# A change to a kernel

A Trainium2 kernel in raw Bass. Each change is traced through the code before it is run; then its result is given, and at the end why.

## The inputs

From the reference program:

~~~python
D_MODEL = 1024
BATCH = 1
SEQ = 512
DEPTH = 1
CHUNK = 64
EPS = 1e-6
RWKV_HEAD = 64
RWKV_HEADS = 8
RWKV_WIDTH = RWKV_HEADS * RWKV_HEAD
DECAY_LORA = 64
ICLR_LORA = 64
GATE_LORA = 128
GN_EPS = 64e-5
MLSTM_HEADS = 4
MLSTM_DK = 64
MLSTM_DV = 128
MLSTM_QK = MLSTM_HEADS * MLSTM_DK
MLSTM_WIDTH = MLSTM_HEADS * MLSTM_DV
CONV_WIDTH = 4
GATE_SOFTCAP = 15.0
MIX_WIDTH = RWKV_WIDTH + MLSTM_WIDTH
RWKV_COLS = 3 * RWKV_WIDTH + DECAY_LORA + ICLR_LORA + GATE_LORA
MLSTM_COLS = 2 * MLSTM_QK + 2 * MLSTM_WIDTH + 2 * MLSTM_HEADS
IN_COLS = RWKV_COLS + MLSTM_COLS
N_GROUPS = 4
EXPERTS_PER_GROUP = 8
N_EXPERTS = N_GROUPS * EXPERTS_PER_GROUP
TOP_K = 2
D_EXPERT = 256
D_CONV = D_MODEL
CONV_WIDTH_2 = 31
SSM_EXPAND = 2
D_INNER = SSM_EXPAND * D_MODEL
HEAD_DIM = 64
N_SSM_HEADS = D_INNER // HEAD_DIM
D_STATE = 128
SSM_CONV_WIDTH = 4
D_XBC = D_INNER + 2 * N_GROUPS * D_STATE
D_FF = ((8 * D_MODEL // 3 + 255) // 256) * 256
NORM_EPS = 1e-6
LN_EPS = 1e-5
def setup_inputs(seed=0):
    out = dict(first_inputs(seed))
    for name, value in second_inputs(seed + 1).items():
        if name != "x":
            out[name + "_2"] = value
    return out
def setup_inputs(seed=0):
    import zlib
    import numpy as np
    out = dict(_drawn_inputs(seed))
    spreads = {}
    factors = {'ada_b': 4.462,
     'mix_norm_w': 7.935,
     'rwkv_w_up': 22.04,
     'rwkv_k_k': 200.0,
     'rwkv_k_a': 4.494,
     'rwkv_gn_w': 64.0,
     'rwkv_gn_b': 200.0,
     'mlstm_conv_b': 200.0,
     'mlstm_i_b': 64.0,
     'mlstm_hn_w': 64.0,
     'ffn_norm_w': 31.816,
     'moe_b_group': 64.0,
     'moe_b_router': 64.0,
     'b_ada_mix_2': 5.571,
     'conv_dw_b_2': 8.0,
     'conv_ln_w_2': 3.976,
     'conv_ln_b_2': 35.732,
     'ssm_conv_b_2': 8.0,
     'd_skip_2': 8.0,
     'ssm_norm_w_2': 3.068,
     'b_ada_ffn_2': 4.781,
     'rwkv_w0': 8.0,
     'mlstm_conv_w': 8.0,
     'mlstm_f_b': 8.0}
    for name, (base, spread) in spreads.items():
        noise = np.random.default_rng([zlib.crc32(name.encode()), seed]).standard_normal(out[name].shape)
        drawn = base * np.exp(spread * noise) if base else spread * noise
        out[name] = __import__('jax').numpy.asarray(drawn.astype(out[name].dtype))
    for name, factor in factors.items():
        out[name] = (out[name] * factor).astype(out[name].dtype)
    return out
~~~

## The kernel

This version passes the check below. Parts that the changes do not touch are left out, as marked.

~~~python
from contextlib import ExitStack
import numpy as np
import concourse.bass as bass
from concourse import mybir
ALU = mybir.AluOpType
ACT = mybir.ActivationFunctionType
F32 = mybir.dt.float32
F32R = mybir.dt.float32r
AX = mybir.AxisListType
P = 128
T = 512
D = 1024
KD = D // P
TT = T // P
RING = 6
MORE = 18
UNIT = 8 * P
PAD = 4
TP = T + PAD
RW = 4
R_TILES = 14
M_TILES = 12
C64 = 64
DECAY = float(np.exp(-0.5))
MH = 4
CAP = 15.0
NE = 32
PAIRS = NE // 2
PAIR_UNITS = 12
MOE_FIRST = 34
MOE_UNITS = PAIRS * PAIR_UNITS
CAP_E = 64
NG = 4
EG = 8
F_TILES = 22
TAPS = 31
# ... lines 37 to 48 left out
COL, NCOL = {}, 0
for _name, _n in COLUMNS:
    COL[_name] = NCOL
# ... lines 52 to 63 left out
SMA, NSMA = {}, 0
# ... lines 65 to 67 left out
MODS = 96
MOD_EARLY = 16
MOD_ARENA = 32
# ... lines 71 to 76 stand in the diff
    "moe_w0": ("v_turned", 4),
    "dt_done": ("moe_w0", 256),
    "moe_w1": ("gate_cols_done", 1),
# ... lines 80 to 110 left out
    "seg_exp": ("m_std", 4),
    "exp_acs": ("r_lora", 2),
    "group_square": ("rate", 4),
# ... lines 114 to 120 stand in the diff
    "y_last": ("m_proj", 12),
    "bonus_b": ("r_proj", 14),
    "c_3_landed": ("columns_landed", 16),
    "mod_landed_out": ("consts_landed", 16),
# ... lines 125 to 181 left out
    "h_tok": ("gn_std", 4),
    "logits": ("w_t", 4),
    "group_arg": ("bv", 8),
# ... lines 185 to 190 stand in the diff
    "ffn_hi": ("ssm_hi", 16),
    "ffn_lo": ("ssm_lo", 16),
    "x_kept": ("h_stored0", 32),
# ... lines 194 to 212 left out
class Steps:
    def __init__(self, engine, semaphore):
        self.engine, self.semaphore, self.count = engine, semaphore, 0
    def mark(self, instruction):
        instruction.then_inc(self.semaphore, 1)
        self.count += 1
    def wait(self):
        self.engine.wait_ge(self.semaphore, self.count)
def two_block_program(nc, x_d, w_d, mod_w_d, c_d, col_d, con_d, sma_d, lora_d, combine_d, h_d, y_d, table_d, x_kept_d, out_d):
    with ExitStack() as ctx:
        signals = {}
        def S(name):
            while name in GOES_ON:
                name = GOES_ON[name][0]
            if name not in signals:
                signals[name] = ctx.enter_context(nc.semaphore(name))
            return signals[name]
        def at_count(name, n):
            semaphore = S(name)
            while name in GOES_ON:
                name, before = GOES_ON[name]
                n = n + before
            return semaphore, n
# ... lines 236 to 239 left out
        def halves(name, over, offset, *shape):
            return nc.alloc_sbuf_tensor_at(name, [P, *shape], F32R, offset=base[over] + 4 * offset)
        ring = sb("ring", [P, RING, UNIT])
        xT = sb("xT", [P, KD, T])
        hT = sb("hT", [P, KD, T])
        col = sb("col", [P, NCOL])
        con = sb("con", [P, NCON])
        sma = sb("sma", [P, NSMA])
        mod = sb("mod", [P, 96])
        late = sb("late", [P, 3, D])
        rstd = sb("rstd", [P, 2, T])
        gain = sb("gain", [P, 8])
# ... lines 252 to 256 left out
        AW = 29920
        arena = sb("arena", [P, AW])
        bank = [ctx.enter_context(nc.psum_tensor(f"bank{b}", [P, T], F32)) for b in range(8)]
        def area(offset, *shape):
            n = int(np.prod(shape))
            assert offset + n <= AW, (offset, n)
            v = arena[:, offset:offset + n]
            if len(shape) == 2:
                v = v.rearrange("p (a b) -> p a b", a=shape[0])
            if len(shape) == 3:
                v = v.rearrange("p (a b c) -> p a b c", a=shape[0], b=shape[1])
            return v
        def column(name, i=0, rows=P):
            return col[0:rows, COL[name] + i:COL[name] + i + 1]
        def constant(name, i=0, n=P, rows=P):
            return con[0:rows, CON[name] + i * n:CON[name] + i * n + n]
        def row_to_all(row, rows, lo=0):
# ... lines 274 to 278 left out
        ident, ones, head_ones = constant("ident"), constant("ones"), constant("head_ones")
# ... lines 280 to 282 left out
        silu_c = late[:, 0, :]
        LATE_SLOTS = [(0, late[:, 1, :], 128), (1, late[:, 2, :], 256), ("_a", arena[:, 0:D], 0), ("_b", arena[:, D:2 * D], 0)]
        OUT_SLOTS = [(0, late[:, 1, :], 224), (1, late[:, 2, :], 352), ("_out", arena[:, 8192:8192 + D], 0)]
        lora_up, g_up = late[:, 1, 0:512], late[:, 1, 512:D]
        router_b = sma[:, SMA["router_b"]:SMA["router_b"] + 36]
        hi_ring_1 = [halves("hi_ring_1a", "arena", 23656, UNIT), halves("hi_ring_1b", "arena", 27752, UNIT)]
        hi_ring_2 = halves("hi_ring_2", "arena", AW - 2 * UNIT, 2, UNIT)
# ... lines 290 to 297 stand in the diff
        ring_r = halves("lo_ring", "ring", 0, RING, UNIT)
        hT_r = halves("h_lo", "hT", 0, KD, T)
        mix_h_hi_r = halves("mix_h_hi", "xT", 0, KD, T)
        dt_lo_r = halves("dt_lo", "sma", SMA["dt"], 8, 32)
        dt_hi_r = ctx.enter_context(nc.sbuf_tensor("dt_hi", [P, 8, 32], F32R))
        m_proj = area(0, M_TILES, TP)
        r_proj = area(6192, R_TILES, TP)
# ... lines 305 to 315 left out
        m_small = area(29336, 64)
        mod_ring = area(19560, MOD_RING, D)
        y_mlstm = area(2064, 4, T)
        def x_in(t, lo=0, n=T):
            return r_proj[:, t, PAD + lo:PAD + lo + n]
        at = {}
# ... lines 322 to 328 left out
        def m_rows(row, lo=0, n=T):
# ... lines 330 to 578 left out
        silu_c2 = area(5152, D)
# ... lines 580 to 693 left out
            def beside(s):
                if s in (0, 2, 4, 6):
                    pairs("rp", s // 2, r_f)
                elif s >= 8:
                    i = (s - 8) // 4
                    turn(i + 1, (kk, b_in, k_f)[i], s % 4)
# ... lines 700 to 948 left out
                    dve.tensor_tensor(into[0].rearrange("p (h t) -> p h t", h=8), bank[at[(kind, q)]][:, :].rearrange("p (h t) -> p h t", h=8), m, ALU.mult).then_inc(S("pairs"), 1)
                else:
                    dve.tensor_tensor(four(into[0]), out[:, 0, :, :], m, ALU.mult)
                    dve.tensor_tensor(four(into[1]), out[:, 1, :, :], m, ALU.mult).then_inc(S("pairs"), 1)
# ... lines 953 to 1048 left out
        first, second = area(7656, TT, EG), area(7696, TT, EG)
        tiny = area(7736, 12 * TT)
        combine = area(7796, TT, NE)
# ... lines 1052 to 1256 left out
            dve.tensor_tensor(combine[:, :, :], picked[:, :, :], rank[:, :, :], ALU.add).then_inc(S("combine"), 1)
# ... lines 1258 to 1401 left out
        def dve_sparse(dve):
# ... lines 1403 to 1405 left out
            def weigh(p, par, stored):
                weight = table_w[:, 2 * p + 1:2 * p + 2] if isinstance(p, int) else table_w[:, bass.ds(p * 2 + 1, 1)]
# ... lines 1408 to 1453 left out
        SH = 8
        y_ssm = area(0, 16, T)
        conv_sig = area(8192, 2, T)
        conv_y = area(9280, KD, T)
# ... lines 1458 to 1488 left out
        DT, DTW, ACS = range(3)
        def ssm_col(which, tt, g):
            c = (which * TT + tt) * NE + SH * g
            return ssm_cols[:, c:c + SH]
        def channel(g, i):
# ... lines 1494 to 1500 stand in the diff
                    i = u // 2
                    if u % 2 == 0:
                        project(("conv_a", g, i), ("conv_y", 2 * (g * TAPS + TAPS - 1) + i + 1), h_tiles, None, None, 6 + i)
                    else:
                        project(("conv_b", g, i), ("conv_gate", 2 * g + i + 1), h_tiles, None, None)
# ... lines 1506 to 1557 left out
            def diag(g, j):
# ... lines 1559 to 1561 left out
                for tt in range(TT):
                    for o in range(2):
                        h = 2 * j + o
                        last = mm(out[64 * o:64 * o + 64, tt * P:tt * P + P], x_dt[:, tt, h * 64:h * 64 + 64], seg[(2 * n + o) % 4][:, tt * P:tt * P + P])
                        if tt == TT - 1:
# ... lines 1567 to 1580 stand in the diff
            for which, row in ((DT, row_dt), (DTW, row_dtw), (ACS, row_acs)):
                for tt in range(TT):
                    c = (which * TT + tt) * NE
                    mm(out[:, c:c + NE], row[0:NE, tt * P:tt * P + P], ident[0:NE, 0:NE])
            mm(out[:, 3 * P:4 * P], ones[0:NE, :], last_rows[0:NE, :]).then_inc(S("ssm_cols_done"), 1)
# ... lines 1586 to 1663 left out
            for n in range(KD):
                project(("g_ssm", n), ("sig", KD + n + 1), h_tiles, None, None)
                project(("ssm_out", n), ("merge_ssm", n + 1), ssm_tiles, "ssm_lo", list(range(1, 17)) if n == 0 else None)
# ... lines 1667 to 1675 stand in the diff
                    ready[0] += 1
            def after(*key):
                upper_through(at[("unit",) + key] + 1)
                act.wait_ge(*at_count("unit_done", at[("unit",) + key]))
# ... lines 1680 to 1722 left out
            def decays(g, j):
# ... lines 1724 to 1726 left out
                for o in range(2):
# ... lines 1728 to 1731 left out
                    for tt in range(TT):
                        last = act.activation(seg[m % 4][:, tt * P:tt * P + P], bank[at[("acs", m)]][:, tt * P:tt * P + P], ACT.Exp,
                                              bias=ssm_col(ACS, tt, g)[:, m % SH:m % SH + 1], scale=-1.0)
# ... lines 1735 to 1852 left out
        def dve_mix2(dve, steps, modulate, mod_bias):
# ... lines 1854 to 1874 left out
                            dve.scalar_tensor_tensor(conv_y[:, k, back:T], u[:, 0:T - back], w, conv_y[:, k, back:T], ALU.mult, ALU.add).then_inc(S("conv_y"), 1)
# ... lines 1876 to 1952 left out
            dve.tensor_copy(ident_r[:, :], ident).then_inc(S("later"), 1)
# ... lines 1954 to 1969 left out
            dve.tensor_tensor(row_dtw[0:NE, :], row_tmp[0:NE, :], row_dt[0:NE, :], ALU.mult).then_inc(S("rows"), 1)
# ... lines 1971 to 2062 left out
            dve.wait_ge(*at_count("mod", 5))
            for n in range(KD):
                dve.wait_ge(*at_count("unit_done", at[("unit", "w_out2", n)]))
                dve.scalar_tensor_tensor(xT[:, n, :], bank[at[("w_out2", n)]][:, :], mod[:, G_2 + n:G_2 + n + 1], xT[:, n, :],
                                         ALU.mult, ALU.add).then_inc(S("x_mix2"), 1)
        ffn_act = area(0, F_TILES, T)
        ffn_silu = area(11264, 2, T)
# ... lines 2070 to 2084 stand in the diff
                act.activation(ffn_hi_r[:, n, :], ffn_act[:, n, :], ACT.Copy).then_inc(S("ffn_hi"), 1)
            for n in range(F_TILES):
                act.wait_ge(*at_count("unit_done", at[("unit", "ffn_gate", n)]))
                if n >= 2:
                    act.wait_ge(*at_count("ffn_act", n - 1))
                act.activation(ffn_silu[:, n % 2, :], bank[at[("ffn_gate", n)]][:, :], ACT.Silu).then_inc(S("ffn_silu"), 1)
# ... lines 2091 to 2093 left out
        def dve_ffn2(dve, steps):
            def lower(n):
                dve.wait_ge(*at_count("ffn_hi", n + 1))
                dve.tensor_tensor(ffn_act_r[:, n, :], ffn_act[:, n, :], ffn_hi_r[:, n, :].bitcast(F32), ALU.subtract).then_inc(S("ffn_lo"), 1)
# ... lines 2098 to 2100 left out
                dve.tensor_tensor(ffn_act[:, n, :], ffn_silu[:, n % 2, :], bank[at[("ffn_up", n)]][:, :], ALU.mult).then_inc(S("ffn_act"), 1)
# ... lines 2102 to 2104 left out
            for n in range(KD):
                dve.wait_ge(*at_count("unit_done", at[("unit", "ffn_down", n)]))
                dve.scalar_tensor_tensor(xT[:, n, :], bank[at[("ffn_down", n)]][:, :], mod[:, G_3 + n:G_3 + n + 1], xT[:, n, :],
                                         ALU.mult, ALU.add).then_inc(S("x_ffn2"), 1)
        def act_square(act, name, k):
            act.activation(hT[:, k, :], xT[:, k, :], ACT.Square).then_inc(S(name + "_square"), 1)
        def act_std(act, name):
            act.wait_ge(*at_count(name + "_sum", 1))
            act.activation(rstd[:, 0, :], bank[at[(name, "sum")]][:, :], ACT.Sqrt, bias=column("eps_norm"), scale=1 / D).then_inc(S(name + "_std"), 1)
        def act_shift(act, name, shift):
# ... lines 2115 to 2121 stand in the diff
            dve.wait_ge(*at_count(name + "_std", 1))
            steps.mark(dve.reciprocal(rstd[:, 1, :], rstd[:, 0, :]))
            steps.wait()
            for k in range(KD):
                g = gain[:, k:k + 1] if scale is not None else column(weight, k)
# ... lines 2127 to 2146 stand in the diff
            def lower(u, done):
# ... lines 2148 to 2164 stand in the diff
                hi, w = hi_unit(u), ring[:, u % RING, :]
                pool.tensor_tensor(hi, w, column("zero").broadcast_to([P, UNIT]), ALU.add).then_inc(S("split_hi"), 1)
                pool.wait_ge(*at_count("split_hi", done))
                pool.tensor_tensor(ring_r[:, u % RING, :], w, hi.bitcast(F32), ALU.subtract).then_inc(S("split"), 1)
# ... lines 2169 to 2178 stand in the diff
            pool.wait_ge(*at_count("gates_hi", 1))
            pool.tensor_tensor(gates_lo_r[:, :, :], gates_w, gates_hi_r[:, :, :].bitcast(F32), ALU.subtract).then_inc(S("gates_lo"), 1)
# ... lines 2181 to 2187 stand in the diff
            def mm(out, lhsT, rhs, start=True, stop=True):
                return pe.matmul(out, lhsT, rhs, start=start, stop=stop, skip_group_check=True)
            def flip(out, x):
                return pe.matmul(out, x, ident, start=True, stop=True, is_transpose=True, skip_group_check=True)
            rotation = [8]
            def take(key, freed_by, b=None):
                if b is None:
                    b = turn[0] % rotation[0]
                    turn[0] = (b + 1) % rotation[0]
                if freed[b] is not None:
                    pe.wait_ge(*at_count(*freed[b]))
                freed[b] = freed_by
                at[key] = b
                return bank[b]
            def project_split(key, freed_by, rhs, ready, counts, b=None):
                out = None
                n = len(rhs)
                for u in range(-(-n // 8)):
                    w_hi, w_lo = (w.rearrange("p (k n) -> p k n", k=8) for w in (
                        hi_unit(unit[0]), ring_r[:, unit[0] % RING, :]))
                    unit[0] += 1
                    pe.wait_ge(*at_count("split", unit[0] - unsplit[0]))
                    if out is None:
                        out = take(key, freed_by, b)
                    for k in range(min(8, n - 8 * u)):
                        i = 8 * u + k
                        if counts:
                            pe.wait_ge(*(at_count(ready, counts[i]) if isinstance(counts[i], int) else at_count(*counts[i])))
                        hi, lo = rhs[i]
                        mm(out[:, :], w_hi[:, k, :], hi, i == 0, False)
                        mm(out[:, :], w_lo[:, k, :], hi, False, False)
# ... lines 2219 to 2237 stand in the diff
                for k in range(KD):
                    w_hi, w_lo = (w[:, k, 4 * i:4 * i + 4] for w in (gates_hi_r, gates_lo_r))
                    hi, lo = h_tiles[k]
                    mm(out[0:MH, :], w_hi, hi, k == 0, False)
# ... lines 2242 to 2261 left out
            r_tiles(11, 12, 13)
            pe_rwkv(pe, mm, flip, take)
# ... lines 2264 to 2282 stand in the diff
                if i < MOD_ARENA:
                    slot, into = i % MOD_RING, mod_ring[:, i % MOD_RING, :]
                    if i >= MOD_RING:
                        sp.wait_ge(*at_count("mod_used", i - MOD_RING + 1))
                elif i < MOD_LATE:
                    slot, into = 1, late[:, 2, :]
                    sp.wait_ge(*at_count("mod_used", i))
                elif i < MOD_OUT:
                    slot, into, _ = LATE_SLOTS[(i - MOD_LATE) % 4]
                    sp.wait_ge(*at_count("mod_used", max(MOD_LATE, i - 3)))
                else:
# ... lines 2294 to 2329 stand in the diff
            for i in range(MOD_ARENA + 5, MOD_LATE):
                load_mod(i)
# ... lines 2332 to 2335 left out
            sp.dma_start(silu_c2, c_d[1:2, :].broadcast_to([P, D])).then_inc(S("c_2_landed"), 16)
            sp.dma_start(x_flat, x_d).then_inc(S("x_landed"), 16)
# ... lines 2338 to 2393 left out
            with sp.Fori(out_units // RING + 9, rounds) as i:
                for u in range(RING):
                    sp.wait_ge(*at_count("unit_done", (i - 1) * RING + u + 1))
                    sp.dma_start(ring[:, u, :], w_d[i * RING + u]).then_inc(S(f"landed{u}"), 16)
            for u in range(total % RING):
                sp.wait_ge(*at_count("unit_done", (rounds - 1) * RING + u + 1))
                sp.dma_start(ring[:, u, :], w_d[rounds * RING + u]).then_inc(S(f"landed{u}"), 16)
            for k in range(KD):
                sp.wait_ge(*at_count("norm_out2_h", k + 1))
                sp.dma_start(out_d[:, k * T:k * T + T], hT[:, k, :]).then_inc(S("stored"), 16)
            sp.wait_ge(*at_count("stored", 16 * KD))
        @block.scalar
        def _(act):
# ... lines 2407 to 2424 stand in the diff
            act.wait_ge(*at_count("pads", 2))
            def r_tile(t):
                if M_TILES + t + 2 < in_units:
                    act_upper(act, M_TILES + t + 2)
                act.wait_ge(*at_count("unit_done", at[("unit", "r", t)]))
                act.activation(x_in(t), bank[at[("r", t)]][:, :], ACT.Copy).then_inc(S("r_proj"), 1)
# ... lines 2431 to 2453 left out
            act_shift(act, "norm_ffn", SH_F)
            act_moe(act, steps)
            for k in range(KD):
# ... lines 2457 to 2462 stand in the diff
                act_square(act, "norm_mix2", k)
            act_std(act, "norm_mix2")
# ... lines 2465 to 2473 left out
            for k in range(KD):
                act.wait_ge(*at_count("x_ffn2", k + 1))
                act_square(act, "norm_out2", k)
            act_std(act, "norm_out2")
# ... lines 2478 to 2486 stand in the diff
                        slot, landed, w = i % MOD_RING, 16 * (i // MOD_RING + 1), mod_ring[:, i % MOD_RING, :]
                    elif i < MOD_LATE:
                        slot, landed, w = 1, 16 * (MOD_ARENA // MOD_RING + i - MOD_ARENA + 1), late[:, 2, :]
                    elif i < MOD_OUT:
                        slot, w, before = LATE_SLOTS[(i - MOD_LATE) % 4]
                        landed = before + 16 * ((i - MOD_LATE) // 4 + 1)
                    else:
                        slot, w, before = OUT_SLOTS[(i - MOD_OUT) % 3]
                        landed = before + 16 * ((i - MOD_OUT) // 3 + 1)
# ... lines 2496 to 2513 stand in the diff
            dve_q_head(dve)
            dve_gate_cols(dve)
# ... lines 2516 to 2532 left out
            for t in range(11, R_TILES):
                dve_shift(dve, t)
                if t < 13:
                    modulate(27 + t, 28 + t)
# ... lines 2537 to 2543 stand in the diff
                                         ALU.mult, ALU.add).then_inc(S("x_mix"), 1)
                modulate(MOD_LATE + 3 * n, MOD_LATE + 3 * n + 3)
            mod_bias(MOD_LATE, MOD_OUT)
            dve.wait_ge(*at_count("mod", 4))
            dve_norm(dve, steps, "norm_ffn", "ffn_norm_w", SC_F)
            dve_moe(dve, steps)
# ... lines 2550 to 2570 stand in the diff
            pool_moe(pool)
            pool.wait_ge(*at_count("smalls_landed", 32))
            pool.tensor_tensor(dt_hi_r[:, :, :], dt_w, column("zero").rearrange("p (a b) -> p a b", a=1).broadcast_to([P, KD, 32]), ALU.add).then_inc(S("dt_hi"), 1)
# ... lines 2574 to 2580 stand in the diff
    kt = k // P
    units = -(-kt // 8)
# ... lines 2583 to 2669 left out
    rows = lambda w: w.reshape(KD, P, -1).transpose(1, 0, 2).reshape(P, -1)
# ... lines 2671 to 2695 left out
    combine = nc.dram_tensor("combine_dram", (NE, T), F32, kind="Internal").ap()
# ... lines 2697 to 2704 left out
~~~

## The check

Each version is built for the chip and then run in the instruction-level simulator with its race detector on. The run must end, and the outputs must be finite and agree with the reference within bounds. A version can fail by a data race, a semaphore race, a deadlock, NaN or inf, wrong values, a read of memory that it has not written, or a refusal by the build. The simulator fills memory that was never written with NaN and refuses most reads of bytes that still belong to an earlier tile.

## Change 1, to the kernel above

~~~diff
--- before.py
+++ after.py
@@ -71,6 +71,7 @@
 MOD_LATE = 40
 MOD_OUT = 64
 MOD_RING = 4
+FIRST = 6
 SH_M, SC_M, G_M, SH_F, SC_F, G_F = (8 * i for i in range(6))
 SH_2, SC_2, G_2, SH_3, SC_3, G_3 = (48 + 8 * i for i in range(6))
 GOES_ON = {
@@ -114,7 +115,7 @@
     "group_mean": ("r_a", 4),
     "group_gain": ("m_state", 3),
     "ln_log": ("smalls_landed", 32),
-    "later": ("x_landed", 32),
+    "later": ("x_landed", 80),
     "mod_landed_a": ("pads", 2),
     "mod_landed_b": ("gates_done", 2),
     "gn_scaled": ("gate_bias", 2),
@@ -185,6 +186,8 @@
     "second_arg": ("u", 8),
     "assigned": ("sa", 16),
     "totals": ("r_state_sum", 7),
+    "combine": ("split_first", 6),
+    "table_clear": ("ones", 1),
     "moe_up": ("y_raw", 8),
     "sparse_act": ("gn_centred", 4),
     "norm_ffn2_hi": ("norm_mix2_hi", 8),
@@ -290,8 +293,25 @@
         SPLIT_1 = M_TILES + R_TILES + KD
         IN_UNITS = 14 * NG
         MIX_UNITS = IN_UNITS + 2 * KD
+        MIX_FIRST = MOE_FIRST + MOE_UNITS
+        FFN_FIRST = MIX_FIRST + MIX_UNITS + 4 * KD
+        hi_start_2 = halves("hi_start_2", "arena", 22616, 2, UNIT)
+        hi_late = halves("hi_late", "late", D, UNIT)
+        hi_ffn = [hi_late[:, :], hi_ring_2[:, FFN_FIRST % 2, :], hi_ring_2[:, 1 - FFN_FIRST % 2, :]]
         def hi_unit(u):
-            return hi_ring_1[u % 2][:, :] if u < SPLIT_1 else hi_ring_2[:, u % 2, :]
+            if u < SPLIT_1:
+                return hi_ring_1[u % 2][:, :]
+            if u < MIX_FIRST + 2:
+                return hi_start_2[:, u - MIX_FIRST, :]
+            if u < FFN_FIRST:
+                return hi_ring_2[:, u % 2, :]
+            return hi_ffn[(u - FFN_FIRST) % 3]
+        first_w = area(6192, FIRST, UNIT)
+        first_lo_r = halves("first_lo", "arena", 6192, FIRST, UNIT)
+        first_hi_r = halves("first_hi", "arena", 13416, FIRST, UNIT)
+        early_ones = area(6192 + FIRST * UNIT, P)
+        def mod_column(i):
+            return i if i >= MOD_EARLY else (SC_M if i % 2 == 0 else SH_M) + i // 2
         in_h_hi_r = halves("in_h_hi", "xT", 0, KD, T)
         gates_lo_r = halves("gates_lo", "sma", SMA["gates"], 8, 8)
         gates_hi_r = ctx.enter_context(nc.sbuf_tensor("gates_hi", [P, 8, 8], F32R))
@@ -1494,7 +1514,7 @@
             return 4 * g + i if i < 4 else (16 if i == 4 else 20) + g
         def n_ssm_conv(g, r, tap):
             return 24 * g + 8 * (r // 2) + 2 * tap + r % 2 + 1
-        def pe_mix2(pe, mm, flip, take, project, rotation):
+        def pe_mix2(pe, mm, flip, take, project, project_both, norm_add, rotation):
             h_tiles = [(mix_h_hi_r[:, k, :], hT_r[:, k, :]) for k in range(KD)]
             def unit_in(g, u):
                 if u < 4:
@@ -1567,14 +1587,16 @@
                             last.then_inc(S("y_diag_done"), 1)
             pe.wait_ge(*at_count("dt_lo", 1))
             out = take(("dt",), ("dt_raw", 1))
-            for k in range(KD):
-                pe.wait_ge(*at_count("norm_mix2_h", k + 1))
+            def dt_rows(k):
                 hi, lo = h_tiles[k]
                 mm(out[0:NE, :], dt_hi_r[:, k, :], hi, k == 0, False)
                 mm(out[0:NE, :], dt_lo_r[:, k, :], hi, False, False)
                 last = mm(out[0:NE, :], dt_hi_r[:, k, :], lo, False, k == KD - 1)
-            last.then_inc(S("dt_done"), 1)
-            for u in range(8):
+                if k == KD - 1:
+                    last.then_inc(S("dt_done"), 1)
+            project_both([(("conv_a", 0, 0), ("conv_y", 2 * (TAPS - 1) + 1), 6), (("conv_b", 0, 0), ("conv_gate", 1), None)],
+                         h_tiles, "norm_mix2_h", dt_rows)
+            for u in range(2, 8):
                 unit_in(0, u)
             out = take(("ssm_cols",), ("ssm_cols", 2))
             pe.wait_ge(*at_count("rows", 2))
@@ -1667,9 +1689,14 @@
             merged_tiles = [(merged_hi_r[:, k, :], merged_r[k][:, :]) for k in range(KD)]
             for n in range(KD):
                 project(("w_out2", n), ("x_mix2", n + 1), merged_tiles, "merged_lo", list(range(1, KD + 1)) if n == 0 else None)
+                if n == 0:
+                    out = take(("norm_ffn2", "sum"), ("norm_ffn2_std", 1))
+                else:
+                    norm_add("norm_ffn2", out, n - 1)
+            norm_add("norm_ffn2", out, KD - 1)
         def act_mix2(act, steps):
             first = at["first_split"]
-            ready = [first]
+            ready = [first + 4]
             def upper_through(u):
                 while ready[0] <= min(u, first + MIX_UNITS - 1):
                     act_upper(act, ready[0])
@@ -2070,15 +2097,20 @@
         ffn_act_r = halves("ffn_act_lo", "arena", 0, F_TILES, T)
         ffn_hi_r = halves("ffn_act_hi", "arena", 12288, F_TILES, T)
         ffn_h_hi_r = halves("ffn_h_hi", "arena", 23552, KD, T)
-        def pe_ffn2(pe, mm, take, project):
+        def pe_ffn2(pe, mm, take, project, project_both, norm_add):
             h_tiles = [(ffn_h_hi_r[:, k, :], hT_r[:, k, :]) for k in range(KD)]
-            for n in range(F_TILES):
-                first = list(range(1, KD + 1)) if n == 0 else None
-                project(("ffn_gate", n), ("ffn_silu", n + 1), h_tiles, "norm_ffn2_h", first)
+            project_both([(("ffn_gate", 0), ("ffn_silu", 1), None), (("ffn_up", 0), ("ffn_act", 1), None)], h_tiles, "norm_ffn2_h")
+            for n in range(1, F_TILES):
+                project(("ffn_gate", n), ("ffn_silu", n + 1), h_tiles, None, None)
                 project(("ffn_up", n), ("ffn_act", n + 1), h_tiles, None, None)
             act_tiles = [(ffn_hi_r[:, k, :], ffn_act_r[:, k, :]) for k in range(F_TILES)]
             for n in range(KD):
                 project(("ffn_down", n), ("x_ffn2", n + 1), act_tiles, "ffn_lo", list(range(1, F_TILES + 1)) if n == 0 else None)
+                if n == 0:
+                    out = take(("norm_out2", "sum"), ("norm_out2_std", 1))
+                else:
+                    norm_add("norm_out2", out, n - 1)
+            norm_add("norm_out2", out, KD - 1)
         def act_ffn2(act, steps):
             def upper(n):
                 act.wait_ge(*at_count("ffn_act", n + 1))
@@ -2115,7 +2147,7 @@
             for k in range(KD):
                 act.wait_ge(*at_count(name + "_scaled", k + 1))
                 act.activation(hT[:, k, :], hT[:, k, :], ACT.Identity, bias=mod[:, shift + k:shift + k + 1]).then_inc(S(name + "_h"), 1)
-        def dve_norm(dve, steps, name, weight, scale, in_place=False):
+        def dve_norm(dve, steps, name, weight, scale, in_place=False, between=None):
             if scale is not None:
                 steps.mark(dve.scalar_tensor_tensor(gain[:, :], mod[:, scale:scale + KD], 1.0,
                                                     col[:, COL[weight]:COL[weight] + KD], ALU.add, ALU.mult))
@@ -2127,20 +2159,27 @@
                 dst = xT if in_place else hT
                 dve.scalar_tensor_tensor(dst[:, k, :], xT[:, k, :], g, rstd[:, 1, :], ALU.mult, ALU.mult).then_inc(
                     S(name + ("_scaled" if scale is not None else "_h")), 1)
+                if between is not None and k:
+                    between(k - 1)
+            if between is not None:
+                between(KD - 1)
         def act_shift_split(act, name, shift, upper_r):
             for k in range(KD):
                 act.wait_ge(*at_count(name + "_scaled", k + 1))
                 act.activation(upper_r[:, k, :], hT[:, k, :], ACT.Identity, bias=mod[:, shift + k:shift + k + 1]).then_inc(S(name + "_hi"), 1)
-        def dve_lower(dve, name, shift, upper_r):
-            for k in range(KD):
-                dve.wait_ge(*at_count(name + "_hi", k + 1))
-                dve.scalar_tensor_tensor(hT_r[:, k, :], hT[:, k, :], mod[:, shift + k:shift + k + 1], upper_r[:, k, :].bitcast(F32),
-                                         ALU.add, ALU.subtract).then_inc(S(name + "_h"), 1)
+        def dve_lower(dve, name, shift, upper_r, k):
+            dve.wait_ge(*at_count(name + "_hi", k + 1))
+            dve.scalar_tensor_tensor(hT_r[:, k, :], hT[:, k, :], mod[:, shift + k:shift + k + 1], upper_r[:, k, :].bitcast(F32),
+                                     ALU.add, ALU.subtract).then_inc(S(name + "_h"), 1)
         def n_landed(u):
             return 16 * ((u if u < MOE_FIRST else u - MOE_UNITS) // RING + 1)
         def act_upper(act, u):
+            if u < FIRST:
+                act.wait_ge(*at_count(f"landed{u}", 16))
+                act.activation(first_hi_r[:, u, :], first_w[:, u, :], ACT.Copy).then_inc(S("split_hi"), 1)
+                return
             act.wait_ge(*at_count(f"landed{u % RING}", n_landed(u)))
-            if u >= 2:
+            if u >= MIX_FIRST + 4 or FIRST + 2 <= u < MIX_FIRST:
                 act.wait_ge(*at_count("unit_done", u - 1))
             act.activation(hi_unit(u), ring[:, u % RING, :], ACT.Copy).then_inc(S("split_hi"), 1)
         def pool_lower(pool, first, count, before):
@@ -2148,17 +2187,24 @@
                 pool.wait_ge(*at_count("split_hi", done))
                 pool.tensor_tensor(ring_r[:, u % RING, :], ring[:, u % RING, :], hi_unit(u).bitcast(F32), ALU.subtract).then_inc(S("split"), 1)
             start = 0
-            if first == 0:
-                for u in range(RING):
-                    lower(u, u + 1)
+            if first == FIRST:
+                for j in range(RING):
+                    lower(first + j, before + j + 1)
+                    if j == 2:
+                        pool.wait_ge(*at_count("unit_done", FIRST))
+                        pool.memset(r_proj[:, :, 0:PAD], 0.0).then_inc(S("pads"), 1)
                 split_gates(pool)
+                start = 1
+            if first == MIX_FIRST:
+                for j in range(RING):
+                    lower(first + j, before + j + 1)
                 start = 1
             with pool.Fori(start, count // RING) as i:
                 for j in range(RING):
                     lower(first + j, i * RING + (before + j + 1))
             for j in range(count // RING * RING, count):
                 lower(first + j, before + j + 1)
-        def pool_split(pool, first, count, before):
+        def pool_split(pool, first, count, before, homes=2):
             def split(u, landed, used, done):
                 pool.wait_ge(*at_count(f"landed{u % RING}", landed))
                 pool.wait_ge(*at_count("unit_done", used))
@@ -2169,10 +2215,10 @@
             with pool.Fori(0, count // RING) as i:
                 for j in range(RING):
                     u = first + j
-                    split(u, i * 16 + n_landed(u), i * RING + (u - 1), i * RING + (before + j + 1))
+                    split(u, i * 16 + n_landed(u), i * RING + (u + 1 - homes), i * RING + (before + j + 1))
             for j in range(count // RING * RING, count):
                 u = first + j
-                split(u, n_landed(u), u - 1, before + j + 1)
+                split(u, n_landed(u), u + 1 - homes, before + j + 1)
         def split_gates(pool):
             pool.wait_ge(*at_count("smalls_landed", 32))
             pool.tensor_tensor(gates_hi_r[:, :, :], gates_w, column("zero").rearrange("p (a b) -> p a b", a=1).broadcast_to([P, KD, 8]), ALU.add).then_inc(S("gates_hi"), 1)
@@ -2181,7 +2227,7 @@
         block = ctx.enter_context(nc.Block())
         @block.tensor
         def _(pe):
-            unsplit = [0]
+            unsplit = [FIRST]
             unit = [0]
             turn = [0]
             freed = [None] * 8
@@ -2219,19 +2265,61 @@
                         last = mm(out[:, :], w_hi[:, k, :], lo, False, i == n - 1)
                     last.then_inc(S("unit_done"), 1)
                 at[("unit",) + key] = unit[0]
-            def norm_sum(name, freed_by):
+            def project_both(keys, rhs, ready, beside=None):
+                outs, pairs = [], []
+                for key, freed_by, b in keys:
+                    pairs.append([w.rearrange("p (k n) -> p k n", k=8) for w in (hi_unit(unit[0]), ring_r[:, unit[0] % RING, :])])
+                    unit[0] += 1
+                    at[("unit",) + key] = unit[0]
+                pe.wait_ge(*at_count("split", unit[0] - unsplit[0]))
+                for key, freed_by, b in keys:
+                    outs.append(take(key, freed_by, b))
+                for k in range(KD):
+                    pe.wait_ge(*at_count(ready, k + 1))
+                    if beside is not None:
+                        beside(k)
+                    hi, lo = rhs[k]
+                    for out, (w_hi, w_lo) in zip(outs, pairs):
+                        mm(out[:, :], w_hi[:, k, :], hi, k == 0, False)
+                        mm(out[:, :], w_lo[:, k, :], hi, False, False)
+                        last = mm(out[:, :], w_hi[:, k, :], lo, False, k == KD - 1)
+                        if k == KD - 1:
+                            last.then_inc(S("unit_done"), 1)
+            def norm_add(name, out, k, by=ones):
+                pe.wait_ge(*at_count(name + "_square", k + 1))
+                last = mm(out[:, :], by, hT[:, k, :], k == 0, k == KD - 1)
+                if k == KD - 1:
+                    last.then_inc(S(name + "_sum"), 1)
+            def norm_sum(name, freed_by, by=ones):
                 out = take((name, "sum"), freed_by)
                 for k in range(KD):
-                    pe.wait_ge(*at_count(name + "_square", k + 1))
-                    last = mm(out[:, :], ones, hT[:, k, :], k == 0, k == KD - 1)
-                last.then_inc(S(name + "_sum"), 1)
+                    norm_add(name, out, k, by)
+            def first_units():
+                outs = [take(("m", u), ("m_proj", u + 1)) for u in range(FIRST)]
+                for k in range(KD):
+                    hi, lo = h_tiles[k]
+                    w = slice(k * P, k * P + P)
+                    pe.wait_ge(*at_count("norm_mix_hi", k + 1))
+                    for u in range(FIRST):
+                        if k == 0:
+                            pe.wait_ge(*at_count("split_first", u + 1))
+                        mm(outs[u][:, :], first_hi_r[:, u, w], hi, k == 0, False)
+                        mm(outs[u][:, :], first_lo_r[:, u, w], hi, False, False)
+                    pe.wait_ge(*at_count("norm_mix_h", k + 1))
+                    for u in range(FIRST):
+                        last = mm(outs[u][:, :], first_hi_r[:, u, w], lo, False, k == KD - 1)
+                        if k == KD - 1:
+                            last.then_inc(S("unit_done"), 1)
+                for u in range(FIRST):
+                    unit[0] += 1
+                    at[("unit", "m", u)] = unit[0]
+            pe.wait_ge(*at_count("ones", 1))
+            norm_sum("norm_mix", ("norm_mix_std", 1), early_ones)
+            h_tiles = [(in_h_hi_r[:, k, :], hT_r[:, k, :]) for k in range(KD)]
+            first_units()
+            for t in range(FIRST, M_TILES):
+                project_split(("m", t), ("m_proj", t + 1), h_tiles, None, None)
             pe.wait_ge(*at_count("consts_landed", 16))
-            norm_sum("norm_mix", ("norm_mix_std", 1))
-            h_tiles = [(in_h_hi_r[:, k, :], hT_r[:, k, :]) for k in range(KD)]
-            def h_counts(first):
-                return list(range(1, KD + 1)) if first else None
-            for t in range(M_TILES):
-                project_split(("m", t), ("m_proj", t + 1), h_tiles, "norm_mix_h", h_counts(t == 0))
             pe.wait_ge(*at_count("gates_lo", 1))
             for i in range(2):
                 out = take(("gate", i), ("gate_raw", i + 1))
@@ -2264,19 +2352,20 @@
             y_tiles = [(y_hi_r[:, RW + n, :], y_mlstm_r[:, n, :]) for n in range(MH)] + [(y_hi_r[:, n, :], y_rwkv_r[:, n, :]) for n in range(RW)]
             for n in range(KD):
                 project_split(("w_out", n), ("x_mix", n + 1), y_tiles, "y_lo", [1, 2, 3, 4, ("y_last", 2), 7, 7, 7] if n == 0 else None)
-            norm_sum("norm_ffn", ("norm_ffn_std", 1))
+                if n == 0:
+                    out = take(("norm_ffn", "sum"), ("norm_ffn_std", 1))
+                else:
+                    norm_add("norm_ffn", out, n - 1)
+            norm_add("norm_ffn", out, KD - 1)
             pe_moe(pe, mm, flip, take, unit, freed)
             norm_sum("norm_out", ("norm_out_std", 1))
             norm_sum("norm_mix2", ("norm_mix2_std", 1))
             at["first_split"] = unit[0]
-            unsplit[0] = unit[0] - SPLIT_1
+            unsplit[0] = unit[0] - (SPLIT_1 - FIRST)
             rotation[0] = 6
-            pe_mix2(pe, mm, flip, take, project_split, rotation)
+            pe_mix2(pe, mm, flip, take, project_split, project_both, norm_add, rotation)
+            pe_ffn2(pe, mm, take, project_split, project_both, norm_add)
             at["splits"] = unit[0] - at["first_split"]
-            norm_sum("norm_ffn2", ("norm_ffn2_std", 1))
-            pe_ffn2(pe, mm, take, project_split)
-            at["splits"] = unit[0] - at["first_split"]
-            norm_sum("norm_out2", ("norm_out2_std", 1))
         @block.sync
         def _(sp):
             def load_mod(i):
@@ -2294,36 +2383,38 @@
                     slot, into, _ = OUT_SLOTS[(i - MOD_OUT) % 3]
                     if i >= MOD_OUT + 3:
                         sp.wait_ge(*at_count("mod_used", i - 2))
-                sp.dma_start(into, mod_w_d[i]).then_inc(S(f"mod_landed{slot}"), 16)
+                sp.dma_start(into, mod_w_d[mod_column(i)]).then_inc(S(f"mod_landed{slot}"), 16)
             def load_unit(u):
-                if u >= RING:
+                if u >= 2 * RING:
                     sp.wait_ge(*at_count("unit_done", u - RING + 1))
-                sp.dma_start(ring[:, u % RING, :], w_d[u]).then_inc(S(f"landed{u % RING}"), 16)
+                into = first_w[:, u, :] if u < FIRST else ring[:, u % RING, :]
+                sp.dma_start(into, w_d[u]).then_inc(S(f"landed{u % RING}"), 16)
             x_flat = xT[:, :, :].rearrange("p a b -> p (a b)")
             sp.dma_start(silu_c, c_d[0:1, :].broadcast_to([P, D])).then_inc(S("c_landed"), 16)
-            for i in range(MOD_RING):
+            for i in range(4):
+                sp.dma_start(x_flat[:, i * 2 * T:(i + 1) * 2 * T], x_d[:, i * 2 * T:(i + 1) * 2 * T]).then_inc(S("x_landed"), 16)
+            units = w_d.shape[0]
+            for u in range(FIRST):
+                load_unit(u)
+                if u == 2:
+                    sp.dma_start(col[:, :], col_d).then_inc(S("columns_landed"), 16)
+            for i in range(MOD_EARLY):
                 load_mod(i)
-            sp.dma_start(col[:, :], col_d).then_inc(S("columns_landed"), 16)
-            sp.dma_start(x_flat, x_d).then_inc(S("x_landed"), 16)
-            for i in range(MOD_RING, MOD_EARLY):
-                load_mod(i)
+            for u in range(FIRST, 2 * RING):
+                load_unit(u)
             sp.dma_start(con[:, :], con_d).then_inc(S("consts_landed"), 16)
-            units = w_d.shape[0]
-            for u in range(RING):
-                load_unit(u)
-                if u == 0:
-                    sp.dma_start(sma[:, :], sma_d).then_inc(S("smalls_landed"), 16)
-                    sp.dma_start(late[:, 1, :], lora_d).then_inc(S("smalls_landed"), 16)
+            sp.dma_start(sma[:, :], sma_d).then_inc(S("smalls_landed"), 16)
+            sp.dma_start(late[:, 1, :], lora_d).then_inc(S("smalls_landed"), 16)
             for i in range(MOD_EARLY, MOD_EARLY + MOD_RING):
                 load_mod(i)
-            for u in range(RING, 2 * RING):
+            in_units = M_TILES + R_TILES
+            for i in range(MOD_EARLY + MOD_RING, MOD_ARENA):
+                if i % 2 == 0:
+                    load_unit(2 * RING + (i - MOD_EARLY - MOD_RING) // 2)
+                load_mod(i)
+            for u in range(3 * RING, in_units):
                 load_unit(u)
-                for i in range(2):
-                    load_mod(MOD_EARLY + MOD_RING + 2 * (u - RING) + i)
-            in_units = M_TILES + R_TILES
-            for u in range(2 * RING, in_units):
-                load_unit(u)
-                if u == 2 * RING:
+                if u == 3 * RING:
                     load_mod(MOD_ARENA)
                 if u >= 22:
                     load_mod(MOD_ARENA + u - 21)
@@ -2407,18 +2498,23 @@
             steps = Steps(act, S("scalar_step"))
             act.wait_ge(*at_count("c_landed", 16))
             act.activation(silu_c, silu_c, ACT.Silu).then_inc(S("silu_c"), 1)
+            for k in range(KD):
+                act.wait_ge(*at_count("x_landed", 16 * (k // 2 + 1)))
+                act_square(act, "norm_mix", k)
+            for u in range(4):
+                act_upper(act, u)
             act.wait_ge(*at_count("columns_landed", 16))
-            act.wait_ge(*at_count("x_landed", 16))
-            for k in range(KD):
-                act_square(act, "norm_mix", k)
             act_std(act, "norm_mix")
+            for u in range(4, FIRST):
+                act_upper(act, u)
             act_shift_split(act, "norm_mix", SH_M, in_h_hi_r)
             in_units = M_TILES + R_TILES
-            for u in range(2):
+            for u in range(FIRST, FIRST + 2):
                 act_upper(act, u)
             act.wait_ge(*at_count("pads", 1))
             for t in range(M_TILES):
-                act_upper(act, t + 2)
+                if t >= FIRST:
+                    act_upper(act, t + 2)
                 act.wait_ge(*at_count("unit_done", at[("unit", "m", t)]))
                 act.activation(m_proj[:, t, PAD:TP], bank[at[("m", t)]][:, :], ACT.Sigmoid if t >= 8 else ACT.Copy).then_inc(S("m_proj"), 1)
             act_mlstm_gates(act, steps)
@@ -2457,6 +2553,8 @@
                 act.wait_ge(*at_count("x_moe", k + 1))
                 act_square(act, "norm_out", k)
             act_std(act, "norm_out")
+            for u in range(MIX_FIRST, MIX_FIRST + 4):
+                act_upper(act, u)
             for k in range(KD):
                 act.wait_ge(*at_count("norm_out_h", k + 1))
                 act.dma_start(x_kept_d[:, k * T:k * T + T], xT[:, k, :]).then_inc(S("x_kept"), 16)
@@ -2478,9 +2576,6 @@
         @block.vector
         def _(dve):
             steps = Steps(dve, S("vector_step"))
-            dve.wait_ge(*at_count("columns_landed", 16))
-            for i, name in enumerate(("mlstm_i_b", "mlstm_f_b")):
-                dve.tensor_scalar(m_small[0:MH, i:i + 1], column(name, rows=MH), 1 / CAP, None, ALU.mult).then_inc(S("gate_bias"), 1)
             def modulate(lo, hi):
                 for i in range(lo, hi):
                     if i < MOD_ARENA:
@@ -2496,18 +2591,40 @@
                     dve.wait_ge(*at_count(f"mod_landed{slot}", landed))
                     if i in (0, 48, MOD_OUT):
                         dve.wait_ge(*at_count("silu_c", 1 + (0, 48, MOD_OUT).index(i)))
-                    dve.scalar_tensor_tensor(w, w, 1.0, silu_c2 if 48 <= i < MOD_OUT else silu_c, ALU.mult, ALU.mult, accum_out=mod[:, i:i + 1]).then_inc(S("mod_used"), 1)
+                    dve.scalar_tensor_tensor(w, w, 1.0, silu_c2 if 48 <= i < MOD_OUT else silu_c, ALU.mult, ALU.mult, accum_out=mod[:, mod_column(i):mod_column(i) + 1]).then_inc(S("mod_used"), 1)
             def mod_bias(lo, hi):
                 dve.wait_ge(*at_count("mod_used", hi))
                 dve.tensor_tensor(mod[:, lo:hi], mod[:, lo:hi], col[:, COL["ada_b"] + lo:COL["ada_b"] + hi], ALU.add).then_inc(S("mod"), 1)
-            modulate(0, MOD_EARLY)
-            mod_bias(0, MOD_EARLY)
-            dve.wait_ge(*at_count("mod", 1))
-            dve_norm(dve, steps, "norm_mix", "mix_norm_w", SC_M)
-            dve_lower(dve, "norm_mix", SH_M, in_h_hi_r)
+            def early_gain(k):
+                dve.wait_ge(*at_count("mod_used", 2 * k + 2))
+                both = slice(SH_M + k, SC_M + k + 1, SC_M - SH_M)
+                bias = slice(COL["ada_b"] + SH_M + k, COL["ada_b"] + SC_M + k + 1, SC_M - SH_M)
+                steps.mark(dve.tensor_tensor(mod[:, both], mod[:, both], col[:, bias], ALU.add))
+                steps.wait()
+                steps.mark(dve.scalar_tensor_tensor(gain[:, k:k + 1], mod[:, SC_M + k:SC_M + k + 1], 1.0, column("mix_norm_w", k), ALU.add, ALU.mult))
+            for u in range(FIRST):
+                dve.wait_ge(*at_count("split_hi", u + 1))
+                dve.tensor_tensor(first_lo_r[:, u, :], first_w[:, u, :], first_hi_r[:, u, :].bitcast(F32), ALU.subtract).then_inc(S("split_first"), 1)
+            dve.wait_ge(*at_count("norm_mix_std", 1))
+            steps.mark(dve.reciprocal(rstd[:, 1, :], rstd[:, 0, :]))
+            dve.wait_ge(*at_count("columns_landed", 16))
+            modulate(0, 2)
+            early_gain(0)
+            for k in range(KD):
+                steps.wait()
+                dve.scalar_tensor_tensor(hT[:, k, :], xT[:, k, :], gain[:, k:k + 1], rstd[:, 1, :], ALU.mult, ALU.mult).then_inc(S("norm_mix_scaled"), 1)
+                if k < KD - 1:
+                    modulate(2 * k + 2, 2 * k + 4)
+                dve_lower(dve, "norm_mix", SH_M, in_h_hi_r, k)
+                if k < KD - 1:
+                    early_gain(k + 1)
+            dve.engine_nop().then_inc(S("mod"), 1)
+            for i, name in enumerate(("mlstm_i_b", "mlstm_f_b")):
+                dve.tensor_scalar(m_small[0:MH, i:i + 1], column(name, rows=MH), 1 / CAP, None, ALU.mult).then_inc(S("gate_bias"), 1)
             modulate(MOD_EARLY, MOD_ARENA)
             mod_bias(MOD_EARLY, MOD_ARENA)
             dve_q_k(dve)
+            dve.wait_ge(*at_count("consts_landed", 16))
             dve_gate_rows(dve, steps)
             for t in range(3):
                 dve_shift(dve, t)
@@ -2537,7 +2654,7 @@
             mod_bias(MOD_ARENA, MOD_LATE)
             dve_rwkv(dve, steps)
             dve.wait_ge(*at_count("mod", 2))
-            dve.wait_ge(*at_count("x_landed", 32))
+            dve.wait_ge(*at_count("x_landed", 80))
             for n in range(KD):
                 dve.wait_ge(*at_count("unit_done", at[("unit", "w_out", n)]))
                 dve.scalar_tensor_tensor(xT[:, n, :], bank[at[("w_out", n)]][:, :], mod[:, G_M + n:G_M + n + 1], xT[:, n, :],
@@ -2550,21 +2667,18 @@
             dve.wait_ge(*at_count("x_moe", KD))
             dve_norm(dve, steps, "norm_out", "final_norm_w", None, in_place=True)
             dve.wait_ge(*at_count("norm_out_h", KD))
-            dve_norm(dve, steps, "norm_mix2", "norm_mix_w_2", SC_2)
-            dve_lower(dve, "norm_mix2", SH_2, mix_h_hi_r)
+            dve_norm(dve, steps, "norm_mix2", "norm_mix_w_2", SC_2, between=lambda k: dve_lower(dve, "norm_mix2", SH_2, mix_h_hi_r, k))
             dve_mix2(dve, steps, modulate, mod_bias)
             dve.wait_ge(*at_count("x_mix2", KD))
-            dve_norm(dve, steps, "norm_ffn2", "norm_ffn_w_2", SC_3)
-            dve_lower(dve, "norm_ffn2", SH_3, ffn_h_hi_r)
+            dve_norm(dve, steps, "norm_ffn2", "norm_ffn_w_2", SC_3, between=lambda k: dve_lower(dve, "norm_ffn2", SH_3, ffn_h_hi_r, k))
             dve_ffn2(dve, steps)
             dve.wait_ge(*at_count("x_ffn2", KD))
             dve_norm(dve, steps, "norm_out2", "final_norm_w_2", None)
         @block.gpsimd
         def _(pool):
             pool.memset(m_proj[:, :, 0:PAD], 0.0).then_inc(S("pads"), 1)
-            pool.memset(r_proj[:, :, 0:PAD], 0.0).then_inc(S("pads"), 1)
-            pool.wait_ge(*at_count("columns_landed", 16))
-            pool_lower(pool, 0, M_TILES + R_TILES, 0)
+            pool.memset(early_ones, 1.0).then_inc(S("ones"), 1)
+            pool_lower(pool, FIRST, M_TILES + R_TILES - FIRST, FIRST)
             pool_rwkv(pool, Steps(pool, S("pool_step")))
             pool.wait_ge(*at_count("y_in_done", 2 * TT))
             pool_split(pool, M_TILES + R_TILES, KD, M_TILES + R_TILES)
@@ -2574,7 +2688,9 @@
             pool.wait_ge(*at_count("dt_hi", 1))
             pool.tensor_tensor(dt_lo_r[:, :, :], dt_w, dt_hi_r[:, :, :].bitcast(F32), ALU.subtract).then_inc(S("dt_lo"), 1)
             pool_lower(pool, at["first_split"], MIX_UNITS, SPLIT_1)
-            pool_split(pool, at["first_split"] + MIX_UNITS, at["splits"] - MIX_UNITS, SPLIT_1 + MIX_UNITS)
+            pool_split(pool, MIX_FIRST + MIX_UNITS, 4 * KD, SPLIT_1 + MIX_UNITS)
+            pool.wait_ge(*at_count("mod_used", MODS))
+            pool_split(pool, FFN_FIRST, at["splits"] - (FFN_FIRST - MIX_FIRST), SPLIT_1 + FFN_FIRST - MIX_FIRST, 3)
 def _units(w, columns=None):
     w = w if columns is None else w[:, columns]
     k, n = w.shape
~~~

### Trace

1. The diff, hunk by hunk.
- Constants: `FIRST = 6`; `later` now follows `("x_landed", 80)`; `combine` follows `split_first` at 6; `table_clear` follows `ones` at 1.
- Homes: `hi_start_2`, `hi_late`, `hi_ffn`; `first_w`, `first_lo_r`, `first_hi_r`, `early_ones` in the arena; `mod_column`.
- `pe_mix2`, `pe_ffn2`: two units share one k loop (`project_both`), and norm sums are interleaved with projections.
- `act_mix2`: `ready = [first + 4]`. `dve_norm` gets `between`; `dve_lower` handles one k.
- `act_upper`, `pool_lower`, `pool_split`: the first six units have their own path, and `homes` is added.
- PE: `first_units`, `norm_add`, a later consts wait. SP: x in four DMAs, new load order.
- ACT: squares gated per x piece. DVE: `split_first`, pairwise early modulation, moved gate bias. Pool: new memset, dropped columns wait, FFN split behind `mod_used`.

2. Arena extents in floats. `m_proj` is 0 to 6192. `first_w` is 6192 to 12336, `early_ones` 12336 to 12464, and `r_proj` ends at 13416. `first_hi` is 13416 to 19560, `mod_ring` 19560 to 23656, and `hi_ring_1a` starts at 23656. No two of the early homes overlap except `first_w`/`first_lo` (in place, same elements) and `r_proj` over `first_w`. Does the `r_proj` pad memset destroy live weights? Pool does `pool.wait_ge(*at_count("unit_done", FIRST))` before it, so all six first units are finished. Closed.

3. Unit loads. `landed0` gets +16 for unit 0 and +16 for unit 6, and `load_unit` waits only for `u >= 2 * RING`. Can unit 6's increments satisfy ACT's wait `landed0 >= 16` for unit 0? Between them SP runs `load_mod(0..15)`. `load_mod(15)` waits `mod_used` 12. DVE reaches its first `modulate` only after `split_hi` 1 to 6, and each `split_hi` follows ACT's landed wait. So unit 6 is issued after unit 0's wait was met. Unit 6 then waits `n_landed(6)` = 32. Closed by the `mod_used` wait. Unit 12 waits `unit_done` 7, the consumer of slot 0's unit 6.

4. The x loads. SP issues
`for i in range(4): sp.dma_start(x_flat[:, i * 2 * T:(i + 1) * 2 * T], ...).then_inc(S("x_landed"), 16)`.
No wait stands between the four. ACT runs `act.wait_ge(*at_count("x_landed", 16 * (k // 2 + 1)))` followed by `act_square(act, "norm_mix", k)`. For k = 0, 1 the wait is 16; k = 2, 3: 32; k = 4, 5: 48; k = 6, 7: 64. Is 16 reached only by piece 0? Each piece spans 128 partitions and so uses 16 SDMA engines, each posting +1. Engines finish independently: if eight engines have posted for pieces 0 and 1 and eight for neither, the count is 16 while half of piece 0 is missing. The Trainium skill's page "DMA: Bandwidth & Descriptors" states this case: with two DMAs in flight on one semaphore, a wait for the first multiple can pass through the second's early completions, and it asks for one semaphore per in-flight slot. Nothing before the waits orders the pieces, unlike step 3. So the waits at 16, 32 and 48 can be met by different increments; only 64 is exact. Before the change there was one x DMA and one wait of 16.

5. Does anything else protect `xT[:, k, :]` for k = 0? ACT's earlier wait is `c_landed`, which concerns another DMA. The square is the first consumer and follows directly. The suspicion stands. Later readers are safe: DVE reads xT after `norm_mix_std`, which comes after all eight squares and hence after 64. The reload adds 16 and is awaited at 80, after the first four are complete; `later` starts from 80, which agrees with 5 * 16.

6. Early modulation. Order of i: even to `SC_M + i//2`, odd to `SH_M + i//2`, so i = 0, 1 fill columns 8 and 0; 14, 15 fill 15 and 7. `early_gain(k)` waits `mod_used` 2k + 2, adds the bias, marks, waits, then makes the gain; the loop's `steps.wait()` precedes the scaled write. ACT reads the shift column after `norm_mix_scaled` k + 1, which follows that bias add. For k = 7 no further modulate runs. `load_mod(4)` waits `mod_used` 1, produced by `modulate(0, 2)`; no cycle.

7. Early PE work. The norm sum takes bank 0, the six first units banks 1 to 6, unit 6 bank 7, unit 7 bank 0 behind `norm_mix_std`. `early_ones` is written by Pool and guarded by `pe.wait_ge(*at_count("ones", 1))`. ACT's `act_std` comes between uppers 0 to 3 and 4, 5, and depends on PE squares only, so DVE's wait for `split_hi` 6 is reachable. `split` starts at unit 6: `unsplit` is 6, so unit 6 waits for `split` 1, and Pool's first lower waits `split_hi` 7. Agrees. `act_upper(8)` waits `unit_done` 7, the last reader of its `hi_ring_1` half.

8. Pool no longer waits `columns_landed` before reading `column("zero")` in `split_gates`. It has waited `unit_done` 6, which follows `norm_mix_h`, which follows DVE's columns wait. Closed. Pool's `split_gates` also waits `smalls_landed` 32, a total of two DMAs.

9. Second block. MIX_FIRST = 34 + 192 = 226. Units 226, 227 use `hi_start_2`, 228 and 229 the two halves of `hi_ring_2`; unit 230 waits `unit_done` 229, the end of unit 228. `ready` = first + 4 matches ACT's four early uppers. Pool lowers 72 units: six in the prologue, then trips 1 to 11. The mix split base becomes SPLIT_1 - FIRST, since six units count on `split_first` instead. The arena's MoE occupants under 22616 to 24664 are in lines left out.

10. FFN. Three homes with `used = u - 2` free the home of u - 3. `hi_late` waits for all 96 modulations. The interleaved norm adds wait squares that depend on the projection before them, already issued; no cycle is visible.

11. Weighing. The semaphore fault of step 4 occurs in the kernel's opening instructions, ahead of everything in steps 9 and 10. It is a wait whose threshold several in-flight DMAs can jointly meet, which the detector is expected to report as a semaphore race. A detector that treats same-queue DMA completions as ordered would let it through, and no other fault was found in the printed lines. The forecast is a semaphore race on `x_landed`.

Verdict before the run: it fails with a semaphore race (chance of passing: 24 in 100).

### Result

The version failed with a semaphore race.

~~~text
SemaphoreRace: Activation (I-10517) waits for semaphore $198 x_landed >= 16, which can be met by SP (I-9731) (incremented it to 16) and also by SP (I-9734) (incremented it to 64): on hardware the wait may pass after either.
~~~

## Trying a fix

Step 4 found this. Activation's I-10517 is the `norm_mix` wait for `x_landed` >= 16, on semaphore $198; SP's I-9731 is the increment to 16 and I-9734 the one to 64, the first and fourth x pieces. Each piece needs its own count.

~~~diff
--- before.py
+++ after.py
@@ -73,4 +73,5 @@
 MOD_RING = 4
 FIRST = 6
+X_PIECES = ("x_landed", "x_piece_1", "x_piece_2", "x_piece_3")
 SH_M, SC_M, G_M, SH_F, SC_F, G_F = (8 * i for i in range(6))
 SH_2, SC_2, G_2, SH_3, SC_3, G_3 = (48 + 8 * i for i in range(6))
@@ -116,5 +117,5 @@
     "group_gain": ("m_state", 3),
     "ln_log": ("smalls_landed", 32),
-    "later": ("x_landed", 80),
+    "later": ("x_landed", 32),
     "mod_landed_a": ("pads", 2),
     "mod_landed_b": ("gates_done", 2),
@@ -187,4 +188,7 @@
     "assigned": ("sa", 16),
     "totals": ("r_state_sum", 7),
+    "consts_landed": ("x_piece_1", 16),
+    "smalls_landed": ("x_piece_2", 16),
+    "split_first": ("x_piece_3", 16),
     "combine": ("split_first", 6),
     "table_clear": ("ones", 1),
@@ -2393,5 +2397,5 @@
             sp.dma_start(silu_c, c_d[0:1, :].broadcast_to([P, D])).then_inc(S("c_landed"), 16)
             for i in range(4):
-                sp.dma_start(x_flat[:, i * 2 * T:(i + 1) * 2 * T], x_d[:, i * 2 * T:(i + 1) * 2 * T]).then_inc(S("x_landed"), 16)
+                sp.dma_start(x_flat[:, i * 2 * T:(i + 1) * 2 * T], x_d[:, i * 2 * T:(i + 1) * 2 * T]).then_inc(S(X_PIECES[i]), 16)
             units = w_d.shape[0]
             for u in range(FIRST):
@@ -2500,5 +2504,5 @@
             act.activation(silu_c, silu_c, ACT.Silu).then_inc(S("silu_c"), 1)
             for k in range(KD):
-                act.wait_ge(*at_count("x_landed", 16 * (k // 2 + 1)))
+                act.wait_ge(*at_count(X_PIECES[k // 2], 16))
                 act_square(act, "norm_mix", k)
             for u in range(4):
@@ -2655,5 +2659,5 @@
             dve_rwkv(dve, steps)
             dve.wait_ge(*at_count("mod", 2))
-            dve.wait_ge(*at_count("x_landed", 80))
+            dve.wait_ge(*at_count("x_landed", 32))
             for n in range(KD):
                 dve.wait_ge(*at_count("unit_done", at[("unit", "w_out", n)]))
~~~

Each square now waits for 16 on its own piece. The reload brings `x_landed` to 32, where `later` starts. `split_first`, `consts_landed` and `smalls_landed` continue the three new semaphores, so their number should not grow; all their increments follow ACT's x waits, through `split_hi` and, for the two loads, `mod_used`. Left-out uses of those names are a small risk. The larger one is a second fault hidden behind the first, likely in arena or ring reuse. Chance of passing: 66 in 100.

The patched version failed with a data race.

~~~text
RaceCondition: Single-core race (core 0)
WRITE(arena) without proper synchronization with prior op READ(hi_start_2_52) which is Pool instruction #165, but this WRITE is only synchronized with Pool instructions through #164.
Prior Instruction I-15536 :  PL TensorTensor wait:S[split_hi]>=R[Pool_tmp_15533] out=[dt.float32r@lo_ring_58_set+4096:[[6144, 128], [1, 1024]]] in=[dt.float32@ring_set+4096:[[6144, 128], [1, 1024]], dt.float32@hi_start_2_52_set:[[2048, 128], [1, 1024]]] op=AluOpType.subtract  update:S[split]++1
Current Instruction I-11442 : ACT Activation wait:S[gate_cols_done]>=258 out=[dt.float32@arena_set+22616:[[29920, 128], [1, 512]]] in=[dt.float32@bank5_set:[[512, 128], [1, 512]], 0, 1, 0] func=ActivationFunctionType.Copy  update:S[m_square]++1
~~~

### A second try, on top of the first

The `x_landed` race is gone; a fault it hid now shows. Pool's I-15536 (#165) reads `hi_start_2` and ring slot 4, its `split_hi` threshold in a register, so it is in the `Fori` of `pool_lower`. ACT's I-11442 writes `arena` at 22616, under that home, ordered only behind #164. Unit 226 has slot 4 (226 = 37 * 6 + 4) and is lowered in the prologue. The loop starts at unit 232, yet its body calls `hi_unit(first + j)`, and j = 0, 1 yield 226 and 227. The change's `hi_start_2` branch broke the old repeat of homes every `RING` units. The body must name the loop's own first units, `start * RING` further on; waiting in ACT would leave wrong upper halves. `pool_split` needs no change: `RING` is a multiple of 2 and 3.

~~~diff
--- before.py
+++ after.py
@@ -2206,5 +2206,5 @@
             with pool.Fori(start, count // RING) as i:
                 for j in range(RING):
-                    lower(first + j, i * RING + (before + j + 1))
+                    lower(first + start * RING + j, i * RING + (before + j + 1))
             for j in range(count // RING * RING, count):
                 lower(first + j, before + j + 1)
~~~

Units 232 to 297 now take `hi_ring_2` by parity, the homes ACT writes. Ring slots stay, since `start * RING` is a multiple of 6, and counts are untouched. The first block's loop starts at unit 12 with the same `hi_ring_1` parity; a start of 0 changes nothing. Units 226 and 227 are lowered before PE passes them, so ACT's later write is likely ordered. What remains is early `hi_start_2` or `hi_ring_2` use over left-out MoE storage, and the FFN part. Chance of passing: 82 in 100.

The patched version passed the check.

The pass confirms both repairs together; the patched version was not run on a chip. It cures both faults and keeps all four x pieces and the peeled prologue, giving up nothing of the change. That the semaphore total does not grow rests on left-out lines. The pass also does not prove the early homes safe over every left-out use of the arena. The printed lines show no further place to mend.

## Why change 1 failed

The rule for the first fault is in the message and in the Trainium skill's "DMA: Bandwidth & Descriptors": the engines of a DMA finish independently, so where nothing orders the DMAs in flight, only a total to which every one of them must contribute in full is exact. Before the change, one early x DMA and a wait for its full 16 protected the squares.

A chip would be harmed too (not run): by the skill page, `act_square` could read x before it lands.

The second fault has its own rule: a helper called with a Python index inside `Fori` fixes its buffer when the kernel is built, so that index must stand for the trips that the loop really runs. Before the change, `hi_unit` used one pair of homes by parity throughout the second block, and an even `RING` kept `first + j` right in each trip. In the failing version, the subtraction for the first two units of each trip of the second block's loop read the home of unit 226 or 227 instead of the home that held the unit's own upper half.

The trace in hindsight. The forecast was right, and step 4 decided it.

Step 2 is false in "except": `early_ones`, 12336 to 12464, also lies inside `r_proj`, 6192 to 13416. This is harmless, as the pad memset waits `unit_done` 6, after the norm sum has read the ones.

Step 7 is false in "depends on PE squares only": ACT makes the squares, PE sums them, and ACT also waits `columns_landed` before `act_std`. Its conclusion stands, as SP issues the column load without waiting for DVE.

Step 9 counts trips 1 to 11 but misses the second fault, so its count of trips closed nothing: it did not ask which home `lower(first + j, ...)` names in them. Step 11's "no other fault was found in the printed lines" was therefore an oversight, since those lines show it. The first try's run reported it as a data race, and the patched version has `first + start * RING + j`. Step 9 also left the arena's MoE occupants open; the pass reports no fault there, but those lines are not printed.

To carry over. When one load is split into several DMAs, check, for each wait on a shared semaphore, that every increment it does not count is ordered after the wait or after the increments it does count; otherwise give each DMA its own semaphore or wait for the total. When a loop's first trip is peeled off, check the indices that a helper maps to buffers in the remaining trips.
